# A change to a kernel

A Trainium2 kernel in raw Bass. Each change is traced through the code before it is run; then its result is given, and at the end why.

## The inputs

From the reference program:

~~~python
D_MODEL = 1024
BATCH = 1
SEQ = 512
DEPTH = 2
GRID_W = 64
CTX_LEN = 256
HEAD_DIM = 64
ROPE_THETA = 10000.0
Q_BLOCK = 128
MLA_HEADS = 8
MLA_Q_RANK = 256
MLA_KV_RANK = 128
MLA_NOPE = 64
MLA_ROPE = 32
MLA_V = 64
SWA_HEADS = 8
SWA_KV_HEADS = 2
SWA_GROUP = SWA_HEADS // SWA_KV_HEADS
WINDOW = 128
DIFF_HEADS = D_MODEL // (2 * HEAD_DIM)
D_FF = 2816
ALPHA = (2 * DEPTH) ** 0.25
BETA = (8 * DEPTH) ** -0.25
LN_EPS = 1e-5
RMS_EPS = 1e-6
NEG_INF = -1e30
N_EVEN = (DEPTH + 1) // 2
N_ODD = DEPTH // 2
EVEN_Q_SIZES = (MLA_Q_RANK, SWA_HEADS * HEAD_DIM)
EVEN_KV_SIZES = (MLA_KV_RANK, MLA_ROPE, SWA_KV_HEADS * HEAD_DIM, SWA_KV_HEADS * HEAD_DIM)
EVEN_Q_COLS = sum(EVEN_Q_SIZES)
EVEN_IN = EVEN_Q_COLS + sum(EVEN_KV_SIZES)
EVEN_OUT = MLA_HEADS * MLA_V + SWA_HEADS * HEAD_DIM
DIFF_QK_COLS = DIFF_HEADS * 2 * HEAD_DIM
ODD_IN = 3 * DIFF_QK_COLS
ODD_OUT = DIFF_HEADS * 2 * HEAD_DIM
DEPTH_2 = 1
SSM_WIDTH = D_MODEL // 2
SSM_GROUP = 16
SSM_STATE = 64
DT_MIN = 1e-3
def setup_inputs(seed=0):
    out = dict(first_inputs(seed))
    for name, value in second_inputs(seed + 1).items():
        if name != "x":
            out[name + "_2"] = value
    return out
def setup_inputs(seed=0):
    import zlib
    import numpy as np
    out = dict(_drawn_inputs(seed))
    spreads = {}
    factors = {'b_mod': 7.227,
     'ln1_g': 2.992,
     'ln1_b': 2.835,
     'ln2_g': 3.077,
     'ffn_conv_b': 8.0,
     'mla_q_norm': 8.0,
     'mla_w_qb': 5.814,
     'mla_kv_norm': 8.0,
     'swa_sink': 31.842,
     'diff_lam_q1': 8.0,
     'diff_lam_k1': 5.751,
     'diff_lam_q2': 38.0,
     'diff_lam_k2': 64.0,
     'diff_subln_g': 64.0,
     'mix_norm_g_2': 2.919,
     'ssm_lam_re_2': 200.0,
     'q_norm_g_2': 29.467,
     'k_norm_g_2': 30.691,
     'cmp_pe_2': 12.269,
     'ffn_norm_g_2': 13.573,
     'ln2_b': 4.091,
     'ssm_lam_im_2': 42.776,
     'ssm_b_re_2': 57.928,
     'ssm_b_im_2': 57.464,
     'ssm_c_re_2': 57.408,
     'ssm_c_im_2': 57.296,
     'ssm_log_dt_2': 44.368}
    for name, (base, spread) in spreads.items():
        noise = np.random.default_rng([zlib.crc32(name.encode()), seed]).standard_normal(out[name].shape)
        drawn = base * np.exp(spread * noise) if base else spread * noise
        out[name] = jnp.asarray(drawn.astype(out[name].dtype))
    for name, factor in factors.items():
        out[name] = (out[name] * factor).astype(out[name].dtype)
    return out
~~~

## The kernel

This version passes the check below. Parts that the changes do not touch are left out, as marked.

~~~python
import math
from contextlib import ExitStack
import numpy as np
import concourse.bass as bass
from concourse import mybir
F32 = mybir.dt.float32
F32R = mybir.dt.float32r
I32 = mybir.dt.int32
ALU = mybir.AluOpType
ACT = mybir.ActivationFunctionType
AX_X = mybir.AxisListType.X
P = 128
D = 1024
KD = D // P
S, L = 512, 256
T = S + L
# ... lines 17 to 19 left out
HD = 64
MLA_H, NOPE, ROPE = 8, 64, 32
MLA_D = NOPE + ROPE
SWA_H, KV_H = 8, 2
DIFF_H = 8
# ... lines 25 to 32 left out
NSA_H = 8
# ... lines 34 to 37 left out
HALF = 12
# ... lines 39 to 48 left out
    for half, ms in halves():
# ... lines 50 to 58 left out
def mod1_chunks(half, m, down=False):
    if down:
        step = HALF - 1 + m if half == 0 else None
    else:
        step = m - 1 if half == 0 else m - 1 + KD
    steps_ = MF - 1 + KD
# ... lines 65 to 75 stand in the diff
EARLY = 2 * KD
def mod_steps():
    steps, given = [], {0: EARLY, 1: 0}
    def step(where, layer, n):
# ... lines 80 to 86 left out
    for half, ms in halves():
# ... lines 88 to 100 left out
    for key in IN2:
# ... lines 102 to 116 left out
CONSTS = [("ident", 128), ("rot64", 128), ("rot32", 32), ("cos64", S), ("sin64", S),
# ... lines 118 to 120 left out
    at, out = 0, {}
# ... lines 122 to 126 left out
C_AT, C_N = columns(CONSTS)
def build(nc, io, known):
# ... lines 129 to 134 left out
    with ExitStack() as ctx:
        def sb(name, shape, dt=F32):
            return ctx.enter_context(nc.sbuf_tensor(name, shape, dt))
        X = sb("X", [P, KD, T])
# ... lines 139 to 142 left out
        Y = sb("Y", [P, Y_N])
# ... lines 144 to 147 left out
        C = sb("C", [P, C_N])
        PR = sb("PR", [P, P_N])
        MOD = sb("MOD", [P, 2, 48, 2])
        silu_c = sb("silu_c", [P, KD, 32])
        stat = sb("stat", [P, 128])
        MT = sb("MT", [P, 2, 2 * P])
        DECAY = sb("DECAY", [P, SSM_T])
        eps = sb("eps", [P, 3])
# ... lines 156 to 158 left out
        PS = [PSA[:, i, :] for i in range(PS_RING)] + [PSF[:, 3584:4096], PSF[:, 3072:3584],
                                                       PSF[:, 512:1024], PSF[:, 1536:2048],
                                                       PSF[:, 2560:3072]]
        PAIR_T = PSF[:, 2048:3584]
        def const(name, rows=slice(0, P)):
            a, n = C_AT[name]
            return C[rows, a:a + n]
        def par(name, lo=0, n=None, rows=slice(0, P)):
            a, m = P_AT[name]
            return PR[rows, a + lo:a + lo + (m - lo if n is None else n)]
        def sem(name):
            return ctx.enter_context(nc.semaphore(name))
# ... lines 171 to 197 left out
        gate_begun = sem("gate_begun")
# ... lines 199 to 204 stand in the diff
        kcmp_squared = sem("kcmp_squared")
# ... lines 206 to 215 left out
        params_landed = sem("params_landed")
# ... lines 217 to 223 stand in the diff
        row_max = sem("row_max")
# ... lines 225 to 231 left out
        states_ready = sem("states_ready")
        x_landed = [sem(f"x_landed{i}") for i in range(4)]
        weights_used = sem("weights_used")
        psum_filled = [sem(f"psum_filled{i}") for i in range(len(PS))]
        psum_drained = [sem(f"psum_drained{i}") for i in range(len(PS))]
        weights_landed = [sem(f"weights_landed{i}") for i in range(W_RING)]
        steps = {"act_step": 0, "dve_step": 0, "pool_step": 0, "rounded": 0, "split": 0}
        given = {}
        def one(name, key=None):
            given[name] = given.get(name, 0) + 1
            known[name, key] = given[name]
            return 1
        def value(name, key=None):
            return known.get((name, key), 1)
        def take(key, at=None):
            if at is None:
                given["jobs"] = given.get("jobs", -1) + 1
                at = given["jobs"] % PS_RING
            given["slot", at] = given.get(("slot", at), 0) + 1
            known["job", key] = (at, given["slot", at])
        def slot(key):
            return known.get(("job", key), (0, 1))[0]
        def turn(key):
            return known.get(("job", key), (0, 1))[1]
# ... lines 256 to 281 left out
        def part(buf, at, *dims):
            n = int(np.prod(dims))
            v = buf[:, at:at + n]
            if len(dims) == 1:
                return v
            names = "abcd"[:len(dims)]
            return v.rearrange(f"p ({' '.join(names)}) -> p {' '.join(names)}",
                               **dict(zip(names, dims)))
# ... lines 290 to 313 left out
        MEANS = {T: part(Y, 16896, P), S: HTMP[:, 0, S:S + P]}
        ROOTS = {T: part(Y, 17024, P), S: HTMP[:, 0, S + P:T]}
        ROOTS2, MIX_SUM = HTMP[:, 1, S:S + P], HTMP[:, 1, S + P:T]
        SQUARES = {"ln1_0": (part(Y, 10240, KD, S), part(Y, 8192, KD, L)),
# ... lines 318 to 322 left out
        for m, at, rest in ((4, 0, 7680), (5, 2048, 8192), (6, 4096, 8704), (7, 10240, 17664)):
# ... lines 324 to 330 left out
        for chunk, buf, at in ((("up", 0, 1), YS, 12288), (("gate", 0, 2), YS, 14336),
                               (("diff_in", 3), YS, 10240), (("diff_in", 4), YS, 12288),
                               (("up", 1, 1), HS, 8192), (("gate", 1, 2), HS, 10240),
                               (("in2", "u", 3), YS, 0), (("in2", "cb", 0), YS, 2048),
                               (("up", 2, 1), YS, 16384), (("gate", 2, 2), YS, 12288)):
            HOMES[chunk] = part(buf, at, 2, CHUNK)
        LN_SCALE, LN_SHIFT = (LNC[:, a:a + 16].rearrange("p (k s) -> p k s", s=2) for a in (0, 16))
# ... lines 338 to 346 left out
        GC = part(Y, 24 * T, 3, T)
# ... lines 348 to 355 stand in the diff
        CB = part(Y, 6144, 4, S)
        EC = (part(Y, 5120, 2, S), part(Y, 11264, 2, S))
        XB = (part(Y, 2048, 2, S), part(Y, 3072, 2, S))
        VB, ZB = part(Y, 18432, 2, S), part(Y, 19456, 2, S)
# ... lines 360 to 367 stand in the diff
        ETMP = part(C, spare + S, S)
        EA = MT[:].rearrange("p a b -> p (a b)").rearrange("p (c i a) -> p c i a", c=2, i=SSM_T)
        EB = silu_c[:].rearrange("p a b -> p (a b)").rearrange("p (c i a) -> p c i a", c=2, i=SSM_T)
        HID = part(Y, 15872, 2, P)
# ... lines 372 to 377 left out
        BP = {3: BB, 2: part(H32, 8192, 2, SSM_T, 32), 1: part(H32, 9216, 2, SSM_T, 32)}
# ... lines 379 to 382 left out
        NP = [part(Y, at, 1024) for at in (8192, 9216, 10240, 14848)]
        NPT = (part(Y, 11264, 1024), part(Y, 13824, 1024))
        PC = part(Y, 12288, 4, 8, 16)
        PCT = part(Y, 12800, S)
        VC = part(Y, 13312, 8, HD)
# ... lines 388 to 421 left out
        PASSES = {key: range(0 if key == "ln1_0" else 4, KD)
# ... lines 423 to 474 left out
        def nsa_width(u):
            return (u[2] + 1) * P
# ... lines 477 to 494 left out
        def _(sp):
# ... lines 496 to 507 left out
            for c in range(3, len(wplan)):
                if c == W_RING:
                    sp.dma_start(C[:], io["consts"]).then_inc(consts_landed, 16)
# ... lines 511 to 522 left out
        def _(pe):
            def mm(out, lhsT, rhs, first, last):
                return pe.matmul(out, lhsT, rhs, start=first, stop=last)
# ... lines 526 to 1076 left out
            pe.wait_ge(psum_drained[3], given["slot", 3])
# ... lines 1078 to 1113 left out
            def chunk_inputs(q):
                keys = [("bu", q, h) for h in range(2)]
# ... lines 1116 to 1121 left out
                for ri in range(2):
                    for j in range(STEP):
                        for r in range(4):
                            key, rows = keys[r // 2], slice(32 * r, 32 * r + 32)
# ... lines 1126 to 1130 left out
            def lag_kernels():
# ... lines 1132 to 1136 left out
                for later in range(2):
                    if later:
                        pe.wait_ge(observed, value("observed", 2))
                    for q in range(4):
                        for ri in range(2):
                            for r in range(4):
                                i, rows = 4 * q + r, slice(32 * r, 32 * r + 32)
# ... lines 1144 to 1169 left out
            HIDDEN_AT = ((4, 6), (7, 8))
# ... lines 1171 to 1179 stand in the diff
                        take(key, at)
                        if turn(key) > 1:
                            pe.wait_ge(psum_drained[slot(key)], turn(key) - 1)
                chunk = ("cmp1", which, part_)
                pe.wait_ge(weights_landed[w_slot(*chunk)], w_turn(*chunk))
                w = W[:, w_slot(*chunk), :].rearrange("p (j c) -> p j c", c=256)
                for m, key in enumerate(keys):
                    for j in range(4):
                        ins = mm(PS[slot(key)][:, 0:32], w[:, j, m * P:(m + 1) * P], XKV[:, which, 4 * part_ + j, :],
                                 part_ == j == 0, part_ == j == 3)
                    if part_ == 3:
                        ins.then_inc(psum_filled[slot(key)], 1)
                if part_ < 3:
# ... lines 1193 to 1206 stand in the diff
                for m in range(2):
                    pe.wait_ge(psum_drained[slot(("hidden", 0, m))], turn(("hidden", 0, m)))
                project(("kcmp",), lambda k: wk[:, k, :], 2, lambda k, lo, n: HK[:, k, :], ((0, 32, 0),), at=7)
            def compressed_values():
                wv = W[:, w_slot("cmp2"), 256:384].rearrange("p (k c) -> p k c", k=2)
                for m in range(2):
                    pe.wait_ge(psum_drained[slot(("hidden", 1, m))], turn(("hidden", 1, m)))
                project(("vcmp",), lambda k: HID[:, k, :], 2, lambda k, lo, n: wv[:, k, :], ((0, HD, 0),), at=8)
                w_last_job(("vcmp",), "cmp2")
# ... lines 1216 to 1231 stand in the diff
            def compressed_turned():
                key = ("cmp_turned",)
                pe.wait_ge(cmp_weights, value("cmp_weights"))
                take(key, 5)
# ... lines 1236 to 1242 left out
            def values_and_gates(between):
# ... lines 1244 to 1250 left out
                for c in range(3):
# ... lines 1252 to 1266 left out
                    else:
# ... lines 1268 to 1278 stand in the diff
                if n == 3:
# ... lines 1280 to 1312 stand in the diff
                take(key, 2)
# ... lines 1314 to 1322 left out
            def nsa_output(u, n):
# ... lines 1324 to 1329 left out
                outs = [PS[slot(key)][HD * t:HD * t + HD, i * P:(i + 1) * P] for t in range(2)]
                if b == 0:
                    for t in range(2):
                        mm(outs[t], VC[:, 2 * p + t, :], PCT[:, i * P:(i + 1) * P], True, False)
                pe.wait_ge(psum_drained[slot((u, "turned"))], turn((u, "turned")))
# ... lines 1335 to 1345 stand in the diff
                if n == 1:
# ... lines 1347 to 1375 left out
        def _(act):
            def link(ins):
                n = steps["act_step"] = steps["act_step"] + 1
                ins.then_inc(act_step, 1)
                act.wait_ge(act_step, n)
            def copy_out(key, dst, rows=slice(0, P), lo=0, n=T, scale=1.0, func=ACT.Copy):
# ... lines 1382 to 1391 stand in the diff
                act.wait_ge(weights_landed[c % W_RING], 16 * (c // W_RING + 1))
# ... lines 1393 to 1404 left out
            def round_input(key, k, src, dst):
                act.wait_ge(input_made, value("input_made", (key, k)))
                act.activation(dst, src, ACT.Copy).then_inc(input_rounded, one("input_rounded", (key, k)))
            def norm_of(key):
# ... lines 1409 to 1411 left out
                def square_of(r, k):
                    lo, n, _ = ranges[r]
                    if pre:
                        tile_ = made_by(key, r, k)
                        act.wait_ge(psum_drained[slot(tile_)], turn(tile_))
                    elif k == KD - 1:
                        at = 5 if r else 4
                        act.wait_ge(psum_drained[at], turn((key, "spread", "mean", r)))
                    else:
                        act.wait_ge(centred, value("centred", (key, r, k)))
                    act.activation(SQUARES[key][r][:, k, :], X[:, k, lo:lo + n], ACT.Square)\
                        .then_inc(squared, one("squared", (key, r, k)))
# ... lines 1424 to 1428 left out
                def root_of(r):
                    q = ranges[r][1] // 4
                    act.wait_ge(psum_filled[5], turn((key, "var", r)))
                    act.activation(ROOTS[n_all][:, 0:q], PS[5][:, 256 * r:256 * r + q], ACT.Sqrt,
                                   bias=eps[:, 1:2] if pre else eps[:, 0:1]).then_inc(psum_drained[5], 1)
                    if mix:
                        act.wait_ge(mix_sums, value("mix_sums", r))
                        act.activation(ROOTS2[:, 0:q], MIX_SUM[:, 0:q], ACT.Sqrt, bias=eps[:, 2:3])\
                            .then_inc(mix_rooted, one("mix_rooted", r))
                def spread_inverse(r):
                    act.wait_ge(psum_drained[5 if r else 4], turn((key, "spread", "inverse", r)))
                def scale_and_round(r, k):
                    lo, n, s = ranges[r]
                    if k < KD and not pre:
# ... lines 1443 to 1446 left out
                        if mix:
                            act.activation(X[:, k, lo:lo + n], X[:, k, lo:lo + n], ACT.Identity,
                                           scale=par("ln2_g", 8 + k, 1), bias=par("ln2_b", 8 + k, 1))\
# ... lines 1450 to 1540 left out
            def feed_forward(f, n):
                for half, ms in halves():
# ... lines 1543 to 1546 left out
                    for m in ms:
# ... lines 1548 to 1570 left out
                        if f == 1 and m == 5:
                            act.wait_ge(angles, value("angles"))
                            act.activation(SM[:, 10, :], SM[:, 9, :], ACT.Sin)
                            act.activation(SM[:, 11, :], SM[:, 9, :], ACT.Sin, scale=0.5).then_inc(sines, one("sines"))
# ... lines 1575 to 1648 left out
            for g in range(2):
                for c in range(3):
                    more_weights(("diff_in", 16 + 4 * g + c))
                if g:
                    act.wait_ge(lambda_logs, value("lambda_logs"))
                    act.activation(stat[:, 34:36], stat[:, 32:34], ACT.Exp).then_inc(lambda_exps, one("lambda_exps"))
# ... lines 1655 to 1701 left out
            def in2(key):
# ... lines 1703 to 1707 left out
                elif what == "cc":
                    if m >= 2:
                        act.wait_ge(psum_drained[slot(("cx", m - 2))], turn(("cx", m - 2)))
                    copy_out(key, ZT[:, m % 2, :], n=S)
                elif what == "q2":
                    if m == 0:
# ... lines 1714 to 1720 stand in the diff
                ps = PS[slot(("lags",))][:, 0:S].rearrange("p (b k c) -> p k b c", b=2, c=32)
                later = X[:, :, S:T].rearrange("p k (b c) -> p k b c", c=P)
                for r in range(4):
                    rows = slice(32 * r, 32 * r + 32)
# ... lines 1725 to 1735 left out
            def hidden_keys():
                for m in range(2):
                    copy_out(("hidden", 0, m), HK[:, m, :], n=32, func=ACT.Gelu_apprx_tanh)
            def hidden_values():
                for m in range(2):
# ... lines 1741 to 1760 stand in the diff
                act.activation(KCS[:, 0:32], ps[:, 0:32], ACT.Square).then_inc(kcmp_squared, one("kcmp_squared"))
# ... lines 1762 to 1778 stand in the diff
                    keep_kernels()
# ... lines 1780 to 1790 stand in the diff
            values_and_gates()
            for n in range(len(NSA_UNITS) + 5):
                if n == 2:
                    copy_out(("cmp_turned",), PCT, n=S)
# ... lines 1795 to 1835 left out
        def _(pool):
            def link(ins):
                n = steps["pool_step"] = steps["pool_step"] + 1
                ins.then_inc(pool_step, 1)
                pool.wait_ge(pool_step, n)
# ... lines 1841 to 1856 left out
            pool.memset(eps[:, 1:2], RMS_EPS).then_inc(constants_set, one("constants_set"))
# ... lines 1858 to 1861 left out
            pool.tensor_copy(KM[64:96, :, :], KR[64:96, :].unsqueeze(1).broadcast_to((32, MLA_H, T))).then_inc(shared_key_spread, one("shared_key_spread"))
# ... lines 1863 to 1885 left out
        def _(dve):
            def link(ins):
                n = steps["dve_step"] = steps["dve_step"] + 1
                ins.then_inc(dve_step, 1)
                dve.wait_ge(dve_step, n)
            tt, ts, stt = dve.tensor_tensor, dve.tensor_scalar, dve.scalar_tensor_tensor
            def early_sums(q):
                key = ("early", q, "sums")
                dve.wait_ge(psum_filled[slot(key)], turn(key))
                tt(MOD[:, 0, 0:16, :].rearrange("p (h c) s -> p h c s", h=2)[:, :, 2 * q:2 * q + 2, :],
                   PS[slot(key)][:, 0:8].rearrange("p (h c s) -> p h c s", h=2, c=2),
                   par("b_mod", 0, 16).rearrange("p (h c) -> p h c", h=2)[:, :, 2 * q:2 * q + 2].unsqueeze(3)
                   .broadcast_to((P, 2, 2, 2)), ALU.add).then_inc(psum_drained[slot(key)], 1)
# ... lines 1899 to 2352 left out
            for n in range(11):
# ... lines 2354 to 2371 left out
                if n == 9:
                    dve.wait_ge(psum_drained[slot(("kva_ms",))], turn(("kva_ms",)))
                    link(dve.reciprocal(RST[:, 1, :], RST[:, 1, :]))
                    stt(KVA, KVA, par("kv_norm"), RST[:, 1, :], ALU.mult, ALU.mult).then_inc(low_rank_normed, one("low_rank_normed", 1))
# ... lines 2376 to 2405 left out
            for n in range(len(units) + 6):
# ... lines 2407 to 2424 left out
                if 1 <= n <= len(units):
# ... lines 2426 to 2428 left out
                    _, s0, s1, inverse, ratio = diff_stat(n - 1)
# ... lines 2430 to 2432 left out
                    stt(p0, p1, ratio, p0, ALU.mult, ALU.add).then_inc(rows_normalised, one("rows_normalised", u))
            dve.wait_ge(head_rooted, value("head_rooted"))
            dve.reciprocal(stat[:, 96:128], stat[:, 96:128]).then_inc(head_inverted, one("head_inverted"))
# ... lines 2436 to 2455 left out
            dve.tensor_reduce(eps[:, 2:3], LN_SCALE[:, :, 1], AX_X, ALU.add)                .then_inc(mix_sums, one("mix_sums", "constant"))
            feed_forward(1, LAT)
            norm_of("ln2_1", lambda m, s: MOD[:, 1, 40 + m, s:s + 1])
            def in2(key):
# ... lines 2460 to 2465 left out
                elif what in ("kc", "vc"):
                    which = {"kc": 0, "vc": 1}[what]
                    dve.wait_ge(psum_filled[slot(key)], turn(key))
# ... lines 2469 to 2477 stand in the diff
                    dve.wait_ge(psum_drained[slot(key)], turn(key))
                    z = CX[:, m, :]
                    link(ts(CV, z, par("conv2", 8 + m, 1), None, ALU.mult))
                    link(stt(CV[:, 1:S], z[:, 0:S - 1], par("conv2", 4 + m, 1), CV[:, 1:S], ALU.mult, ALU.add))
# ... lines 2482 to 2487 left out
            def chunk_states(q):
# ... lines 2489 to 2505 left out
                for t in range(4):
                    i, cols = 4 * q + t, slice(t * CHUNKS, (t + 1) * CHUNKS)
# ... lines 2508 to 2545 left out
                dve.wait_ge(observed, value("observed", j))
# ... lines 2547 to 2565 stand in the diff
                for q in range(4):
# ... lines 2567 to 2600 stand in the diff
            mx = stat[:, 64:96]
            link(dve.tensor_reduce(mx, rows_, AX_X, ALU.max))
            link(ts(mx, mx, NEG / 10, None, ALU.max))
            tt(rows_, rows_, mx.unsqueeze(2).broadcast_to((P, 32, 16)), ALU.subtract).then_inc(cmp_shifted, one("cmp_shifted"))
            dve.wait_ge(cmp_exped, value("cmp_exped"))
# ... lines 2606 to 2612 stand in the diff
            m4 = mx.rearrange("p (i h) -> p i h", i=4)
            link(tt(m4, m4, g0, ALU.mult))
            tt(rows_, rows_, mx.unsqueeze(2).broadcast_to((P, 32, 16)), ALU.mult).then_inc(cmp_weights, one("cmp_weights"))
            for n in range(len(NSA_UNITS) + 6):
                if n in (6, 8, 10):
                    more_weights(("in2", "vg", (n - 6) // 2))
                if n < len(NSA_UNITS):
# ... lines 2620 to 2622 left out
                    both = PS[slot(key)].rearrange("p (t c) -> p t c", t=2)
# ... lines 2624 to 2627 left out
                if 2 <= n < len(NSA_UNITS) + 2:
# ... lines 2629 to 2631 left out
                    _, sums, inverse = nsa_stat(n - 2)
# ... lines 2633 to 2636 left out
                    for t in range(2):
                        rows = NP[(n - 2) % 4][:, t * S:t * S + w]
# ... lines 2639 to 2691 left out
def tiles(a):
    return a.reshape(-1, P, a.shape[-1]).transpose(1, 0, 2)
def column(v):
    return v.reshape(-1, P).T
# ... lines 2696 to 2701 stand in the diff
            return cols(i["w_mod"][key[1]], P * key[2])
# ... lines 2703 to 2721 left out
        if what in ("mix0", "mix1", "mix2", "diff_in"):
            name = {"mix0": "ab_w_out", "mix1": "diff_w_out", "mix2": "w_out_2", "diff_in": "diff_w_in"}[what]
            return cols(i[name][0], P * key[1])
        if what in ("gate", "up"):
# ... lines 2726 to 2729 left out
        if what == "down":
# ... lines 2731 to 2733 left out
            return cols(w[first:min(first + D, (HALF * P, D_FF)[half])], P * m)
        if what == "in2":
            w, name = i["w_in_2"][0], key[1]
# ... lines 2737 to 2746 stand in the diff
            return tiles(i["cmp_w1_2"][0, key[1], 512 * key[2]:512 * key[2] + 512])
        if what == "cmp2":
            wk, wv = tiles(i["cmp_w2_2"][0, 0]), tiles(i["cmp_w2_2"][0, 1])
            return np.concatenate([np.concatenate([wk, wk], 2).reshape(P, -1), wv.reshape(P, -1)], 1)
        if what == "mg":
            return cols(i["w_in_2"][0], 3352 + D * key[2] + P * key[1])
        if what == "glu":
# ... lines 2754 to 2760 stand in the diff
    for n, key in enumerate(plan):
# ... lines 2762 to 2764 left out
def pack_params(i):
    def states(v):
        return v.reshape(SSM_T, P).T
    def rows(v, n=1):
        return np.broadcast_to(v.reshape(1, -1), (P, v.size))
    cols = {
# ... lines 2771 to 2785 left out
        "kn": np.tile(i["k_norm_g_2"][0].T, (2, 1)),
# ... lines 2787 to 2790 left out
        cols[n] = np.concatenate([column(i[n][0]), column(i[n][1])], 1)
# ... lines 2792 to 2831 left out
    return np.concatenate([c[n] for n, _ in CONSTS], 1).astype(np.float32), rope32.reshape(P, -1)
# ... lines 2833 to 2846 left out
    for _ in range(2):
# ... lines 2848 to 2855 left out
~~~

## The check

Each version is built for the chip and then run in the instruction-level simulator with its race detector on. The run must end, and the outputs must be finite and agree with the reference within bounds. A version can fail by a data race, a semaphore race, a deadlock, NaN or inf, wrong values, a read of memory that it has not written, or a refusal by the build. The simulator fills memory that was never written with NaN and refuses most reads of bytes that still belong to an earlier tile. The race detector takes semaphore waits and drains, with what follows from them, as order. Queue order serves between TensorE's matmuls and transposes, except in the row-tile case below; on another engine it does not order a compute instruction's write after an earlier compute instruction's read, whatever the distance. It also counts as data races, when nothing orders them, two engines on one PSUM bank and 32-partition quadrant, reads included; two matmuls from different row tiles of one tiling mode into one bank and quadrant; and two Pool instructions in which different Q7 cores both read or both write the same 16 partitions, the cores being counted from each operand's start partition. A wait on an engine's compute instruction covers its earlier compute instructions. Most reads of SBUF or PSUM bytes last written under another tensor's name are refused, padding included.

## Change 1, to the kernel above

~~~diff
--- before.py
+++ after.py
@@ -65,11 +65,13 @@
     return range(0) if step is None or step < 0 else range(48 * step // steps_, 48 * (step + 1) // steps_)
 IN2 = ([("u", m) for m in range(4)] + [("cb", m) for m in range(4)]
        + [(w, m) for m in range(4) for w in ("cc", "cx")]
-       + [(w, g) for w in ("kc", "vc") for g in range(KV_H)] + [("q2", m) for m in range(4)]
-       + [(w, g) for g in range(KV_H) for w in ("ksel", "kwin")]
+       + [("kc", 0), ("vc", 0)] + [("q2", m) for m in (2, 3, 0, 1)] + [("ksel", 0), ("kwin", 0)]
        + [("vg", c) for c in range(3)])
-CMP_AT = [(key, ("cmp1", n // 4, n % 4)) for n, key in enumerate(IN2[18:26])] + [(("kwin", 0), ("cmp2",))]
-QK_JOBS = IN2[20:28]
+IN2_TILES = IN2[4:24]
+HIDDEN_STEP = 14
+CMP_AT = [(IN2_TILES[HIDDEN_STEP + n // 2], ("cmp1", n // 4, n % 4)) for n in range(8)] + [(("ksel", 0), ("cmp2",))]
+QK_JOBS = IN2[18:24]
+HEAD_OF = [p + 4 * t for p in range(4) for t in range(2)]
 STEP = 4
 CHUNKS = S // STEP
 TURNED_AT = {14: (3, 2), 15: (1,), 17: (0,)}
@@ -199,6 +201,8 @@
         gate_ready = sem("gate_ready")
         head_rooted = sem("head_rooted")
         head_inverted = sem("head_inverted")
+        head_inverse_ready = sem("head_inverse_ready")
+        head_columns_set = sem("head_columns_set")
         head_squared = sem("head_squared")
         input_ready = sem("input_ready")
         kcmp_normed = sem("kcmp_normed")
@@ -217,7 +221,6 @@
         phasor_parts = sem("phasor_parts")
         phasors = sem("phasors")
         pool_step = sem("pool_step")
-        qk_normed = sem("qk_normed")
         qk_squared = sem("qk_squared")
         residual_scaled = sem("residual_scaled")
         rope_done = sem("rope_done")
@@ -348,8 +351,8 @@
         U = part(H32, 8192, 4, S)
         CX = part(H32, 8192 + 2048, 4, S)
         QN = part(Y, 0, 4, S)
-        KSL = part(Y, 2048, KV_H, S)
-        KWN = part(Y, 3072, KV_H, S)
+        KSL = part(Y, 2048, S)
+        KWN = part(Y, 3072, S)
         VSL = part(Y, 4096, 4, P)
         VWN = part(Y, 4608, 4, P)
         XKV = part(Y, 5120, 2, 16, 32)
@@ -360,8 +363,9 @@
         CV = VB[:, 0, :]
         OB = part(Y, 8192, STEP - 1, 2, SSM_T, 32)
         OBJ = [OB[:, j] for j in range(STEP - 1)] + [part(Y, 0, 2, SSM_T, 32)]
-        QSQ = part(Y, 8192, 2, S)
-        QR = part(Y, 9216, 2, S)
+        QSQ = part(Y, 8192, 4, S)
+        HEAD_ROOTS = part(Y, 10240, 2, P)
+        PICK = part(Y, 20480, 64)
         ZT = part(Y, 4096, 2, S)
         spare = C_AT["cos64"][0]
         SM = part(C, spare, 32, SSM_T)
@@ -1171,9 +1175,8 @@
             def hidden(which, part_):
                 keys = [("hidden", which, m) for m in range(2)]
                 if part_ == 0:
-                    for g in range(2):
-                        key = (("kc", "vc")[which], g)
-                        pe.wait_ge(psum_drained[slot(key)], turn(key))
+                    key = (("kc", "vc")[which], 0)
+                    pe.wait_ge(psum_drained[slot(key)], turn(key))
                     for h in range(2):
                         pe.wait_ge(psum_drained[slot(("bu", 3, h))], turn(("bu", 3, h)))
                     for key, at in zip(keys, HIDDEN_AT[which]):
@@ -1193,14 +1196,34 @@
                     ins.then_inc(weights_used, last_use(*chunk))
                 else:
                     w_last_job(keys[1], *chunk)
-            def norm_sums(j, at=None):
-                key = QK_JOBS[j] + ("ms",)
-                pe.wait_ge(qk_squared, value("qk_squared", QK_JOBS[j]))
+            def norm_sums(key, jobs, at):
                 take(key, at)
                 if turn(key) > 1:
                     pe.wait_ge(psum_drained[slot(key)], turn(key) - 1)
-                mm(PS[slot(key)][:, 0:S], const("m64"), QSQ[:, j % 2, :], True, True)\
-                    .then_inc(psum_filled[slot(key)], 1)
+                pe.wait_ge(head_columns_set, value("head_columns_set"))
+                for j in jobs:
+                    pe.wait_ge(qk_squared, value("qk_squared", QK_JOBS[j]))
+                for q in range(4):
+                    for g, j in enumerate(jobs):
+                        ins = mm(PS[slot(key)][32 * g:32 * g + 32, 0:P], PICK[:, 30 - 2 * q:62 - 2 * q],
+                                 QSQ[:, j % 4, q * P:(q + 1) * P], q == 0, q == 3)
+                ins.then_inc(psum_filled[slot(key)], 1)
+            def norm_spread(which, jobs, ats):
+                pe.wait_ge(head_inverse_ready, value("head_inverse_ready", which))
+                for at in ats:
+                    key = ("inverse", which, at)
+                    take(key, at)
+                    if turn(key) > 1:
+                        pe.wait_ge(psum_drained[at], turn(key) - 1)
+                for q in range(4):
+                    for g, j in enumerate(jobs):
+                        rows, out = slice(32 * g, 32 * g + 32), PS[ats[g // 2]][:, (g % 2) * S + q * P:(g % 2) * S + q * P + P]
+                        for h in range(2):
+                            c = 32 * g + 2 * q + h
+                            ins = mm(out[HD * h:HD * h + HD, :], const("ident", rows)[:, c:c + 1].broadcast_to((32, HD)),
+                                     HEAD_ROOTS[rows, which, :], True, True)
+                            if q == 3 and h == 1 and g % 2 == 1:
+                                ins.then_inc(psum_filled[ats[g // 2]], 1)
             def compressed_keys():
                 pe.wait_ge(weights_landed[w_slot("cmp2")], w_turn("cmp2"))
                 wk = W[:, w_slot("cmp2"), 0:256].rearrange("p (k c) -> p k c", k=2)
@@ -1216,16 +1239,15 @@
             def compressed_scores():
                 pe.wait_ge(kcmp_normed, value("kcmp_normed"))
                 key = ("cmp_scores",)
-                pe.wait_ge(psum_drained[slot(("kwin", 0, "ms"))], turn(("kwin", 0, "ms")))
-                take(key, 0)
+                take(key, 1)
                 if turn(key) > 1:
                     pe.wait_ge(psum_drained[slot(key)], turn(key) - 1)
                 ps = PS[slot(key)]
                 for h in range(NSA_H):
-                    r = slice(HD * (h % 2), HD * (h % 2) + HD)
-                    g = h // 4
+                    g = h % 2
+                    r = slice(HD * g, HD * g + HD)
                     for i in range(4):
-                        at = (h % 2) * S + (i * 4 + h // 2) * 16
+                        at = g * S + (i * 4 + h // 2) * 16
                         ins = mm(ps[:, at:at + 16],
                                  QN[r, h // 2, i * P:(i + 1) * P], KC[r, g * 16:(g + 1) * 16], True, True)
                 ins.then_inc(psum_filled[slot(key)], 1)
@@ -1268,11 +1290,13 @@
                         w_last_job(("vg_out", 1), *chunk)
             def between_values(c):
                 if c == 0:
-                    norm_sums(6, 7)
-                    norm_sums(7, 1)
+                    norm_sums(("k_ms",), (4, 5), 7)
+                    norm_spread(0, range(4), (0, 1))
+                else:
+                    norm_spread(1, (4, 5), (0,))
                     compressed_scores()
             chunk_inputs(0)
-            for n, key in enumerate(IN2[4:28]):
+            for n, key in enumerate(IN2_TILES):
                 tile(key, ("in2",) + key, HS2, LAT)
                 if n % 4 == 3 and n < 12:
                     chunk_inputs(n // 4 + 1)
@@ -1280,33 +1304,32 @@
                     lag_kernels()
                 if n % 4 == 0 and 4 <= n <= 16:
                     read_out(n // 4 - 1)
-                if 14 <= n < 22:
-                    hidden((n - 14) // 4, (n - 14) % 4)
-                if n >= 18:
-                    norm_sums(n - 18, 6 if n % 2 else 4)
-                if n == 22:
+                if HIDDEN_STEP <= n < HIDDEN_STEP + 4:
+                    for step in (2 * (n - HIDDEN_STEP), 2 * (n - HIDDEN_STEP) + 1):
+                        hidden(step // 4, step % 4)
+                if n == 19:
+                    norm_sums(("q_ms",), range(4), 6)
+                if n == 18:
                     compressed_keys()
                     compressed_values()
             pe.wait_ge(kcmp_squared, value("kcmp_squared"))
             project(("kcmp_ms",), lambda k: const("m64"), 1, lambda k, lo, n: KCS[:, 0:32], ((0, 32, 0),), at=7)
-            for at in range(4):
-                pe.wait_ge(psum_drained[at], given["slot", at])
             given["jobs"] = 4 * (given["jobs"] // 4) + 3
-            for key in (("ksel", 0, "ms"), ("vcmp",)):
-                pe.wait_ge(psum_drained[slot(key)], turn(key))
+            pe.wait_ge(psum_drained[slot(("vcmp",))], turn(("vcmp",)))
             values_and_gates(between_values)
             def nsa_scores(u, n):
                 _, p, i, b = u
                 key = (u, "scores")
-                if n in (1, 16):
-                    pe.wait_ge(qk_normed, value("qk_normed", ("kwin", p // 2)))
+                if n < 2:
+                    keys = ("inverse", 1, 0)
+                    pe.wait_ge(psum_drained[slot(keys)], turn(keys))
                 take(key, n % 2)
                 if turn(key) > 1:
                     pe.wait_ge(psum_drained[slot(key)], turn(key) - 1)
                 for t in range(2):
                     r = slice(HD * t, HD * t + HD)
                     ins = mm(PS[slot(key)][:, t * S:t * S + nsa_width(u)], QN[r, p, i * P:(i + 1) * P],
-                             (KSL, KWN)[b][r, p // 2, 0:nsa_width(u)], True, True)
+                             (KSL, KWN)[b][r, 0:nsa_width(u)], True, True)
                 ins.then_inc(psum_filled[slot(key)], 1)
             def nsa_turn(u, n):
                 key, i = (u, "turned"), u[2]
@@ -1335,11 +1358,10 @@
                 for c in range(i + 1):
                     for t in range(2):
                         at = (t * (i + 1) + c) * P
-                        ins = mm(outs[t], (VSL, VWN)[b][:, c, (p // 2) * HD:(p // 2 + 1) * HD],
+                        ins = mm(outs[t], (VSL, VWN)[b][:, c, t * HD:(t + 1) * HD],
                                  NPT[n % 2][:, at:at + P], False, b == 1 and c == i)
                 if i == 3 and b:
                     ins.then_inc(psum_filled[slot(key)], 1)
-            pe.wait_ge(psum_drained[slot(("ksel", 1, "ms"))], turn(("ksel", 1, "ms")))
             for n in range(len(NSA_UNITS) + 4):
                 if n < len(NSA_UNITS):
                     nsa_scores(NSA_UNITS[n], n)
@@ -1382,10 +1404,10 @@
                 act.wait_ge(psum_filled[slot(key)], turn(key))
                 ps = PS[slot(key)]
                 act.activation(dst, ps[rows, lo:lo + n], func, scale=scale).then_inc(psum_drained[slot(key)], 1)
-            def root(key, dst, n, which, scale=1.0):
+            def root(key, dst, n, which, scale=1.0, rows=slice(0, P)):
                 act.wait_ge(psum_filled[slot(key)], turn(key))
                 ps = PS[slot(key)]
-                act.activation(dst, ps[:, 0:n], ACT.Sqrt, bias=eps[:, which:which + 1],
+                act.activation(dst, ps[rows, 0:n], ACT.Sqrt, bias=eps[rows, which:which + 1],
                                scale=scale).then_inc(psum_drained[slot(key)], 1)
             def round_weights(n):
                 c = w_index[splits[n]]
@@ -1714,7 +1736,7 @@
                         act.wait_ge(psum_filled[slot(("y", 3))], turn(("y", 3)))
                     copy_out(key, QN[:, m, :], n=S)
                 elif what in ("ksel", "kwin"):
-                    copy_out(key, {"ksel": KSL, "kwin": KWN}[what][:, m, :], n=S)
+                    copy_out(key, {"ksel": KSL, "kwin": KWN}[what], n=S)
                 more_weights(("in2",) + key)
             def keep_kernels():
                 act.wait_ge(psum_filled[slot(("lags",))], turn(("lags",)))
@@ -1741,20 +1763,16 @@
                     key = ("hidden", 1, m)
                     act.wait_ge(psum_filled[slot(key)], turn(key))
                     src = PS[slot(key)][:, 0:32].rearrange("p (g c) -> p g c", g=2)
+                    dst = HID[:, m, :].rearrange("p (h g c) -> p h g c", g=2, c=16)
                     for g in range(2):
-                        dst = HID[:, m, 64 * g:64 * g + 64].rearrange("p (h c) -> p h c", c=16)
-                        ins = act.activation(dst, src[:, g, :].unsqueeze(1).broadcast_to((P, 4, 16)),
+                        ins = act.activation(dst[:, :, g, :], src[:, g, :].unsqueeze(1).broadcast_to((P, 4, 16)),
                                              ACT.Gelu_apprx_tanh)
                     ins.then_inc(psum_drained[slot(key)], 1)
             def square_of(j):
                 what, m = QK_JOBS[j]
                 act.wait_ge(psum_drained[slot((what, m))], turn((what, m)))
-                act.activation(QSQ[:, j % 2, :], {"q2": QN, "ksel": KSL, "kwin": KWN}[what][:, m, :],
+                act.activation(QSQ[:, j % 4, :], QN[:, m, :] if what == "q2" else {"ksel": KSL, "kwin": KWN}[what],
                                ACT.Square).then_inc(qk_squared, one("qk_squared", QK_JOBS[j]))
-            def root_of(j):
-                if j >= 2:
-                    act.wait_ge(qk_normed, value("qk_normed", QK_JOBS[j - 2]))
-                root(QK_JOBS[j] + ("ms",), QR[:, j % 2, :], S, 1)
             def keep_compressed():
                 act.wait_ge(psum_filled[slot(("kcmp",))], turn(("kcmp",)))
                 ps = PS[slot(("kcmp",))]
@@ -1762,17 +1780,15 @@
                 copy_out(("kcmp",), KC, n=32)
             for key in IN2[:4]:
                 in2(key)
-            for n, key in enumerate(IN2[4:28]):
-                if n == 18:
+            for n, key in enumerate(IN2_TILES):
+                if n == 16:
                     hidden_keys()
                     square_of(0)
-                    square_of(1)
-                if n >= 19:
-                    root_of(n - 19)
-                    square_of(n - 17)
-                if n == 22:
+                if 16 <= n < 19:
+                    square_of(n - 15)
+                if n == 18:
                     hidden_values()
-                if n == 23:
+                if n == 19:
                     keep_compressed()
                 in2(key)
                 if n == 3:
@@ -1780,11 +1796,11 @@
                 if n % 4 == 0 and 4 <= n <= 16:
                     q = n // 4 - 1
                     copy_out(("y", q), U[:, q, :], n=S, func=ACT.Gelu_apprx_tanh)
+            root(("q_ms",), HEAD_ROOTS[:, 0, :], P, 1)
+            square_of(4)
+            square_of(5)
             root(("kcmp_ms",), KCS[:, 32:64], 32, 1)
-            root_of(5)
-            square_of(7)
-            root_of(6)
-            root_of(7)
+            root(("k_ms",), HEAD_ROOTS[0:64, 1, :], P, 1, rows=slice(0, 64))
             act.wait_ge(cmp_shifted, value("cmp_shifted"))
             flat = PC[:].rearrange("p a b c -> p (a b c)")
             act.activation(flat, flat, ACT.Exp).then_inc(cmp_exped, one("cmp_exped"))
@@ -2469,9 +2485,11 @@
                     ps = PS[slot(key)]
                     for half in range(2):
                         rows = slice(64 * half, 64 * half + 64)
-                        src = ps[rows, 0:S].rearrange("p (b j s) -> p j b s", b=16, s=2)[:, :, :, half]
                         pe_ = par("pe", 16 * which, 16, rows).unsqueeze(2).broadcast_to((64, 16, 16))
-                        ins = tt(XKV[rows, which, :, 16 * m:16 * m + 16], src, pe_, ALU.add)
+                        for g in range(2):
+                            of = slice(64 * g, 64 * g + 64)
+                            src = ps[of, 0:S].rearrange("p (b j s) -> p j b s", b=16, s=2)[:, :, :, half]
+                            ins = tt(XKV[rows, which, :, 16 * g:16 * g + 16], src, pe_, ALU.add)
                     ins.then_inc(psum_drained[slot(key)], 1)
                 more_weights(("in2",) + key)
                 if what == "cx":
@@ -2547,19 +2565,22 @@
             def spread_values():
                 dve.wait_ge(psum_filled[slot(("vcmp",))], turn(("vcmp",)))
                 ps = PS[slot(("vcmp",))]
-                for h in range(NSA_H):
-                    a, _ = C_AT["head_rows"]
-                    ins = ts(VC[:, h, :], ps[:, 0:HD], C[:, a + h:a + h + 1], None, ALU.mult)
-                ins.then_inc(psum_drained[slot(("vcmp",))], 1)
+                tt(VC, ps[:, 0:HD].unsqueeze(1).broadcast_to((P, NSA_H, HD)),
+                   const("head_rows").unsqueeze(2).broadcast_to((P, NSA_H, HD)), ALU.mult)\
+                    .then_inc(psum_drained[slot(("vcmp",))], 1)
             def norm_heads(j):
                 what, m = QK_JOBS[j]
-                buf, gain = {"q2": (QN, stat[:, 38:39]), "ksel": (KSL, par("kn", 1, 1)),
+                buf, gain = {"q2": (QN[:, m, :], stat[:, 38:39]), "ksel": (KSL, par("kn", 1, 1)),
                              "kwin": (KWN, par("kn", 2, 1))}[what]
-                dve.wait_ge(psum_drained[slot((what, m, "ms"))], turn((what, m, "ms")))
-                r = QR[:, j % 2, :]
-                link(dve.reciprocal(r, r))
-                stt(buf[:, m, :], buf[:, m, :], gain, r, ALU.mult, ALU.mult)\
-                    .then_inc(qk_normed, one("qk_normed", QK_JOBS[j]))
+                key = ("inverse", j // 4, j % 4 // 2)
+                dve.wait_ge(psum_filled[slot(key)], turn(key))
+                ins = stt(buf, buf, gain, PS[slot(key)][:, (j % 2) * S:(j % 2 + 1) * S], ALU.mult, ALU.mult)
+                if j % 2:
+                    ins.then_inc(psum_drained[slot(key)], 1)
+            def invert_roots(which):
+                key, roots = ((("q_ms",), HEAD_ROOTS[:, 0, :]), (("k_ms",), HEAD_ROOTS[0:64, 1, :]))[which]
+                dve.wait_ge(psum_drained[slot(key)], turn(key))
+                dve.reciprocal(roots, roots).then_inc(head_inverse_ready, one("head_inverse_ready", which))
             link(ts(stat[:, 38:39], par("qn"), HD ** -0.5, None, ALU.mult))
             def add_skip():
                 dve.wait_ge(psum_drained[slot(("lags",))], turn(("lags",)))
@@ -2567,34 +2588,36 @@
                     ins = stt(lag_kernel(0, q), const("ident"), par("ssm_d", q, 1), lag_kernel(0, q),
                               ALU.mult, ALU.add)
                 ins.then_inc(kernels_ready, one("kernels_ready"))
-            for n, key in enumerate(IN2[4:28]):
+            for n, key in enumerate(IN2_TILES):
                 if n % 4 == 0 and n < 16:
                     chunk_states(n // 4)
                 if n < STEP:
                     observe(n)
                 if n in (6, 10):
                     chunk_phasors(n // 4 + 1)
-                if n == 23:
+                if n == 19:
                     spread_values()
-                if n >= 19:
-                    norm_heads(n - 19)
+                if n == 16:
+                    link(dve.memset(PICK, 0.0))
+                    dve.memset(PICK[0:HD, 30:31], 1.0 / HD)
+                    dve.memset(PICK[HD:P, 31:32], 1.0 / HD).then_inc(head_columns_set, one("head_columns_set"))
                 in2(key)
                 if n == 3:
                     add_skip()
+            invert_roots(0)
             dve.wait_ge(psum_drained[slot(("kcmp_ms",))], turn(("kcmp_ms",)))
             link(dve.reciprocal(KCS[:, 32:64], KCS[:, 32:64]))
             stt(KC, KC, par("kn", 0, 1), KCS[:, 32:64], ALU.mult, ALU.mult).then_inc(kcmp_normed, one("kcmp_normed"))
-            norm_heads(5)
-            norm_heads(6)
+            invert_roots(1)
+            for j in range(6):
+                norm_heads(j)
             dve.wait_ge(psum_filled[slot(("cmp_scores",))], turn(("cmp_scores",)))
             ps = PS[slot(("cmp_scores",))]
             mask = const("cmp_mask").rearrange("p (a c) -> p a c", a=4)
-            for i in range(4):
-                for odd in range(2):
-                    at = odd * S + 64 * i
-                    ins = tt(PC[:, i].rearrange("p (h o) c -> p h o c", o=2)[:, :, odd, :],
-                             ps[:, at:at + 64].rearrange("p (h c) -> p h c", c=16),
-                             mask[:, i, :].unsqueeze(1).broadcast_to((P, 4, 16)), ALU.add)
+            for odd in range(2):
+                ins = tt(PC[:, :, odd::2, :],
+                         ps[:, odd * S:odd * S + 256].rearrange("p (i h c) -> p i h c", i=4, c=16),
+                         mask.unsqueeze(2).broadcast_to((P, 4, 4, 16)), ALU.add)
             ins.then_inc(psum_drained[slot(("cmp_scores",))], 1)
             dve.wait_ge(psum_drained[slot(("cmp_scores",))], turn(("cmp_scores",)))
             rows_ = PC[:].rearrange("p a b c -> p (a b) c")
@@ -2606,7 +2629,6 @@
             link(dve.tensor_reduce(mx, rows_, AX_X, ALU.add))
             link(ts(mx, mx, 1e-30, None, ALU.max))
             link(dve.reciprocal(mx, mx))
-            norm_heads(7)
             for j in range(2):
                 dve.wait_ge(psum_drained[slot(("vg_out", j))], turn(("vg_out", j)))
             g0 = GT[:].rearrange("p i (h b) -> p i h b", b=3)[:, :, :, 0]
@@ -2696,6 +2718,8 @@
 def pack_weights(i):
     def cols(w, at, n=P):
         return tiles(w[:, at:at + n])
+    def by_pair(w, n):
+        return np.concatenate([w[:, n * h:n * h + n] for h in HEAD_OF], 1)
     def one(key):
         what = key[0]
         if what == "mod":
@@ -2737,10 +2761,11 @@
             at = {"u": 0, "cb": 512, "cc": 1024, "cx": 1536, "q2": 2048, "kc": 2560, "vc": 2688,
                   "ksel": 2816, "kwin": 3072, "vg": 0}[name]
             if name in ("kc", "vc", "ksel", "kwin"):
-                at += 64 * key[2]
-                return tiles(np.concatenate([w[:, at:at + 64]] * 2, 1))
+                return cols(w, at)
+            if name == "q2":
+                return cols(by_pair(w[:, 2048:2560], HD), P * key[2])
             if name == "vg":
-                both = tiles(np.concatenate([w[:, 2944:3072], w[:, 3200:3328], w[:, 3328:3352]], 1))
+                both = tiles(np.concatenate([w[:, 2944:3072], w[:, 3200:3328], by_pair(w[:, 3328:3352], 3)], 1))
                 return both[:, 3 * key[2]:3 * key[2] + 3]
             return cols(w, at + P * key[2])
         if what == "cmp1":
@@ -2754,7 +2779,8 @@
             glu = i["ssm_w_glu_2"][0]
             return np.concatenate([cols(glu, P * key[1]), cols(glu, D + P * key[1])], 1)
         if what == "ycy":
-            return np.concatenate([cols(i["conv_w_out_2"][0], P * key[1]), cols(i["nsa_w_o_2"][0], P * key[1])], 1)
+            heads = by_pair(i["nsa_w_o_2"][0].T, HD).T
+            return np.concatenate([cols(i["conv_w_out_2"][0], P * key[1]), cols(heads, P * key[1])], 1)
         raise KeyError(key)
     plan = plan_weights()
     out = np.zeros((len(plan), P, CHUNK), np.float32)
~~~

### Trace

1. Hunks in order.
- Plan: `IN2` shrinks, and `IN2_TILES=IN2[4:24]` has 20 tiles: cb 0-3, cc/cx 4-11, kc 12, vc 13, q2 (2,3,0,1) at 14-17, ksel 18, kwin 19. `QK_JOBS` has six jobs, and `HEAD_OF` is new.
- Semaphores `head_inverse_ready` and `head_columns_set` are added; `qk_normed` goes.
- Buffers: `KSL`/`KWN` become [P,S]. `QSQ` is Y 8192..10240, `HEAD_ROOTS` 10240..10496, `PICK` 20480..20544.
- PE: `hidden` waits on one kc/vc job. `norm_sums` packs squares into 32-row strips. `norm_spread` is new. `compressed_scores` moves from slot 0 to slot 1. The waits on slots 0-3, `("ksel",0,"ms")`, `("kwin",0,"ms")` and `("ksel",1,"ms")` go.
- ACT: `root` gains rows, `HID` gets head-pair order, squares move to n=16..18, and two roots replace eight.
- DVE: `XKV` is filled from two row halves, `VC` in one op, `norm_heads` reads PSUM, and `invert_roots` and the `PICK` memsets are new.
- Host: weights are permuted by `by_pair`.

2. Head order. `HEAD_OF` is 0,4,1,5,2,6,3,7. Pair p holds heads p and p+4, whose KV groups are 0 and 1. `compressed_scores` uses `g = h % 2` with matching rows, and `VSL/VWN` use `t*HD`. Queries, gates and output weights all pass through `by_pair`. `HID` as (h g c) puts row 16*(2h'+g)+c at packed head 2h'+g, the order in which `PC` is filled by `odd::2`. The values agree.

3. `XKV` halves. Before, tile m held group m twice. Now one tile holds group 0 in rows 0-63 and group 1 in 64-127. `src` reads `ps[of]` with of=64g and writes `rows`=64*half at columns 16g. The PSUM input starts at partition 64g, and the output and `pe_` at 64*half. There is one PSUM and one SBUF input, so the two-SBUF-input quadrant hazard does not arise. Every column of `XKV` is still written.

4. `PICK`. Zeros go to all 64 columns behind a `link`; then [0:64,30] and [64:128,31] get 1/64. For q=0, columns 30:62 put the heads in output rows 0 and 1; for q=3, columns 24:56 put them in 6 and 7. The highest index is 61, inside 64. Strip g covers partitions 32g..32g+31, with start at q==0 and stop at q==3. Do the interleaved groups clear each other? For q_ms, four groups share a bank but sit in different quadrants, and the Trainium skill's PSUM page puts zero regions per bank and quadrant, so they are independent. Strip rows 8-31 receive finite zeros, and Sqrt with eps keeps the reciprocal finite.

5. Spread matmuls. lhsT is `ident[rows, c]` broadcast to 64 columns, with c=32g+2q+h. It selects strip row 2q+h, the head and token block just packed. Row tiles 0, 32, 64 and 96 write in `ats[g//2]` at column (g%2)*S, so each row tile gets its own bank: 0, 1, 2, 3. No two row tiles share one. `HEAD_ROOTS[0:64,1]` suffices for jobs 4 and 5.

6. Which banks are the slots? `PS` is the ring plus PSF 3584:4096 (slot 4), 3072:3584 (5), 512:1024 (6), 1536:2048 (7), 2560:3072 (8). `nsa_scores` uses ring slots to column 2*S=1024, so slot i is columns 1024i..1024i+1023. Slot 0 is banks 0 and 1, and slot 1 is banks 2 and 3. Slot 6 is bank 1 and slot 7 is bank 3. The removed waits fit: scores in slot 0 waited for `("kwin",0,"ms")` in slot 6, and unit scores in slot 1 waited for `("ksel",1,"ms")` in slot 7. The counters are separate, so `take(key, 1)` waits only on `psum_drained[1]`, not on slot 7's own counter.

7. q_ms in slot 6, bank 1. The spread for g=1 writes bank 1. Can it pass the root's read? `norm_spread(0)` waits on `head_inverse_ready` 0. `invert_roots(0)` increments that only after `psum_drained[slot(("q_ms",))]`, which ACT's root increments. This one is ordered.

8. k_ms in slot 7, bank 3. `between_values(0)` issues `norm_sums(("k_ms",), (4, 5), 7)`, which writes PSF 1536:1664, rows 0-63. Then comes `norm_spread(0, range(4), (0, 1))`. For q=0, g=3 its output is `PS[1][:, 512:640]`, PSF 1536:1664, on partitions 0-63 and 64-127: the same bytes. The reader is ACT's `root(("k_ms",), HEAD_ROOTS[0:64, 1, :], P, 1, rows=slice(0, 64))`. What orders that read before the PE write?
- `head_inverse_ready` 0 depends on q_ms only, and ACT runs root q_ms before squares 4 and 5, root kcmp_ms and root k_ms.
- `psum_drained[0]` and `psum_drained[1]` at turn-1 belong to earlier slot users. The body of `values_and_gates` is left out. Every increment that ACT's code has after root k_ms also follows its wait for `cmp_shifted`, which needs scores PE issues later, so a PE wait here for one of those would deadlock instead of ordering this.
- `psum_drained[7]` is awaited inside `norm_sums` only at turn-1, the user before k_ms.
- `invert_roots(1)`, which does wait for the k_ms drain, is awaited only by `norm_spread(1)`, issued later.
No printed line orders them.

9. Timing. PE leaves `norm_sums` once squares 4 and 5 are done. By then `invert_roots(0)` can already be finished, so PE goes on to the spread while ACT wakes on `psum_filled[7]`. The write to bank 3 meets the root's read, or precedes it and replaces the sums. Either way this is an unordered access and a bank conflict in quadrants 0 and 1.

10. Squares at n=16. `QSQ` lies over `OB` (8192..11264). ACT's `square_of(0)` and `square_of(1)` run before `in2(("q2",0))`, which carries the wait on `("y", 3)`. PE issues `read_out(3)` at n=16 after tile 16. Does `read_out` read `OBJ[0]`? Its body is left out, so a second race here is possible but not proven.

11. DVE `norm_heads` and `compressed_scores`. `norm_heads` reads one PSUM operand and drains at odd j. `compressed_scores` in slot 1 waits for the drain by j=3. `nsa_scores` waits for the drain of ("inverse",1,0), after j=5 and in DVE order after all the others. These close.

12. Deadlock check. k_ms needs squares 4 and 5, which follow root q_ms, which needs PE's q_ms at n=19. ACT's kcmp root needs `kcmp_ms`, issued before the values. No cycle shows. Whether `between` is also called with c=2 is in left-out lines.

13. Weighing. The head permutation and the strip arithmetic hold. The first certain fault is bank 3, where the query spread overwrites the key sums with no wait for slot 7's drain. The possible `OB` race would fall in the same class. The forecast is a data race.

Verdict before the run: it fails with a data race (chance of passing: 4 in 100).

### Result

The version failed with a data race.

~~~text
RaceCondition: Single-core race (core 0)
READ(Y) without proper synchronization with prior op WRITE(Y) which is Activation instruction #933, but this READ is only synchronized with Activation instructions through #930.
Prior Instruction I-20444 : ACT Activation wait:S[psum_drained2]>=160 out=[dt.float32@Y_set+8192:[[20736, 128], [1, 512]]] in=[dt.float32@Y_set+1024:[[20736, 128], [1, 512]], 0, 1, 0] func=ActivationFunctionType.Square  update:S[qk_squared]++1
Current Instruction I-13923 :  PE Matmult wait:S[states_ready]>=4 out=[dt.float32@PSA_set+1028:[[4096, 32], [4, 127]]] in=[dt.float32@Y_set+3072:[[20736, 128], [1, 127]], dt.float32@Y_set+8576:[[20736, 128], [1, 32]]] start_tensor_calc=False stop_tensor_calc=False tile_size=(128, 32) tile_position=(0, 0) 
~~~

## Trying a fix

Step 10: #933 is `square_of(0)` (`QN` at 1024, `QSQ` at 8192); the PE reads 8576 in `OB`, likely in `read_out(3)`. Waiting for `("y", 3)` before the squares orders them. Step 8's unordered bank 3 needs a wait for the k_ms drain.

~~~diff
--- before.py
+++ after.py
@@ -1292,4 +1292,5 @@
                 if c == 0:
                     norm_sums(("k_ms",), (4, 5), 7)
+                    pe.wait_ge(psum_drained[slot(("k_ms",))], turn(("k_ms",)))
                     norm_spread(0, range(4), (0, 1))
                 else:
@@ -1784,4 +1785,5 @@
                 if n == 16:
                     hidden_keys()
+                    act.wait_ge(psum_filled[slot(("y", 3))], turn(("y", 3)))
                     square_of(0)
                 if 16 <= n < 19:
~~~

The squares now follow the fill that `in2` already awaits before `q2` 0, so no new cycle appears. The k_ms wait needs only ACT's root, which precedes `cmp_shifted`, so it should end. No buffer or count changes. Left-out lines remain the risk: earlier users of the `PICK` columns, the order inside `values_and_gates`, and whether `between` is also called with c=2. A pass is somewhat more likely than not. Chance of passing: 62 in 100.

The patched version passed the check.

The run confirms the two waits together, in the simulator, not on a chip. The first cures the reported race and only brings forward a wait that ACT meets in `in2` anyway. No run tested either wait alone, and "unordered" rests partly on left-out lines of `values_and_gates`. The second wait orders more than needed: of the query spread only g=3 writes bank 3, yet slot 0's half also loses its overlap with the k_ms root.

## Why change 1 failed

The check's rule decides: a write on one engine and another engine's read of the same bytes must be ordered by semaphore waits or drains, or by what follows from them. Before the change the squares began at n == 18, after ("q2", 0) at n == 16, whose `in2` waits for the readout; the change puts the first two squares ahead of that `in2` call. A chip could be harmed too: the Trainium skill's architecture page says engines synchronise only through semaphores, so squares can replace `OB` values still needed.

The trace in hindsight. The forecast of a data race was right, but it rested on step 8's bank 3 overlap, not on the race that was reported.

Step 10 named the right buffers, the early squares and the wait on ("y", 3), then stopped at the left-out `read_out` body. The result shows that a race is there; that the PE read belongs to `read_out(3)` is still inferred, from its address in `OB` and from the wait that cures it.

Step 13, "The first certain fault is bank 3", is not borne out: the run reported the race in Y, and step 8 rests partly on left-out lines. Step 9, "PE leaves `norm_sums` once squares 4 and 5 are done", is incomplete: PE also needs slot 7's previous drain, the kcmp_ms root, which ACT runs after those squares. Step 1 puts the squares at "n=16..18"; jobs 4 and 5 come after the loop.

The bank 3 fault is likely real, though no run reported it. The patched version closes it with a wait for the k_ms drain.

To carry over. When a reordered loop moves a write to a reused buffer earlier, list the waits it used to follow on its own engine, including waits inside a helper such as `in2`, and check that each one that orders it against other uses of those bytes still comes before it, or that other waits or drains give the same order.
